# Forward pass of a small transformer with several attention kinds

A Trainium2 kernel in Tile, and a series of changes to it. Each change is traced through the code, then its result is given.

The kernel runs 256 tokens of width 1024 through feed-forward, attention and MLP blocks on one core. `plan` fixes the order of all weight pieces; `load` fetches up to `NRAW` pieces ahead on the sync queue, and `pump_one` either adds a piece into a modulation sum or splits it into a high part `wh` and a low part `wl`. Matmuls with weights take three products of these parts and the activations' parts into the PSUM banks of the tags `acc` and `mm`, with `start` on the first matmul of a bank. Side work such as `position_bias`, `scores` and `head` is written as generators that advance in steps between the main matmuls. The framework derives the waits between engines and DMAs from the tiles that each instruction reads and writes.

## The inputs

The reference program's inputs, by name, type and shape:

~~~text
x: float32 [1, 256, 1024]
c: float32 [1, 1024]
w_ada: float32 [1, 1024, 9216]
b_ada: float32 [1, 9216]
g_pre: float32 [1, 3, 1024]
g_post: float32 [1, 3, 1024]
w_ffn_gate: float32 [1, 2, 1024, 2816]
w_ffn_up: float32 [1, 2, 1024, 2816]
w_ffn_down: float32 [1, 2, 2816, 1024]
w_in: float32 [1, 1024, 3656]
g_kidx: float32 [1, 64]
rel_bias: float32 [32, 8]
g_out_a: float32 [1, 512]
g_out_b: float32 [1, 512]
w_out: float32 [1, 1024, 1024]
attn_norm_g_2: float32 [2, 1024]
w_qkv_a_2: float32 [1, 1024, 3072]
lambda_q1_2: float32 [1, 64]
lambda_k1_2: float32 [1, 64]
lambda_q2_2: float32 [1, 64]
lambda_k2_2: float32 [1, 64]
subln_g_2: float32 [1, 128]
w_o_a_2: float32 [1, 1024, 1024]
kv_in_norm_g_2: float32 [1024]
w_dkv_2: float32 [1024, 320]
kv_norm_g_2: float32 [256]
w_ukv_2: float32 [256, 2048]
w_dq_2: float32 [1, 1024, 384]
q_norm_g_2: float32 [1, 384]
w_uq_2: float32 [1, 384, 1536]
w_o_b_2: float32 [1, 1024, 1024]
mlp_norm_g_2: float32 [2, 1024]
w_up_2: float32 [2, 1024, 4096]
w_down_2: float32 [2, 4096, 1024]
final_norm_g_2: float32 [1024]
~~~

## The kernel

This version passes the check below. Parts that the changes do not touch are left out, as marked.

~~~python
import math
from contextlib import ExitStack
import numpy as np
import concourse.bass as bass
import concourse.tile as tile
from concourse import mybir
from concourse._compat import with_exitstack
F32 = mybir.dt.float32
F32R = mybir.dt.float32r
BF16 = mybir.dt.bfloat16
AF = mybir.ActivationFunctionType
ALU = mybir.AluOpType
PSUM = bass.MemoryType.PSUM
DRAM = bass.MemoryType.DRAM
P = 128
S = 256
D = 1024
KD = D // P
NFF = 2816 // P
NFF2 = 4096 // P
NEG = -1.0e30
TAKEN = -3.0e38
TOPK = 64
EPS = 1e-6
SUBLN_EPS = 1e-5
LAMBDA_INIT = 0.8 - 0.6 * math.exp(-0.0)
WI_SCALE = 512.0 ** -0.5
MLA_SCALE = 192.0 ** -0.5
BIASW = 384
NR = 7
NW = 7
NW2 = 5
NW3 = 4
AHEAD = NR - 2
RAWC = 1024
GRP = 6
GRPO = 3
MF = 3
RATE = (0.5, 1.0, 1.0, 0.5)
YS = 2
TR = 2
MIXA = (10, 20, 20)
MB = 6
LOS = {("dqk", 1, 0): "pool", ("woa", 6): "alt", ("wdkv", 0): "pool"}
LASTA = 256
# ... lines 46 to 50 left out
GSP = {2: 1, 8: 1}
LO0 = "pool"
YH = (1, 1, 1, 1, 1)
EACH = (1, 1, 1)
MG = 1
NF = 4
NRAW = 7
M0 = 7
SPARE = (3, 3)
MSP = (2, 0)
MLE = 1
TQ = 1
C_C = 0
C_GPRE = 8
C_GOUTA = 32
C_GOUTB = 36
C_ATT = 40
C_MLP = 56
C_KVIN = 72
C_KV = 80
C_QN = 82
C_SUB = 85
C_KIDX = 86
C_BADA = 87
NCOLS = 160
K_ID = 0
K_CM = 128
K_SM = 256
K_L = 384
K_ROPE = 512
NCONST = 768
def ffn_seq(M, start, grp, lead=0):
    ops, d = [], 0
    for m in range(start, M):
        ops.append(("up", m))
        for _ in range(0 if m < lead - 1 else 2 if m > start or not start else 0):
            if d < min(m, M - grp):
                ops.append(("dn", d))
# ... lines 89 to 93 left out
def plan():
    out = []
    def ffn(f, start, ada, rate):
        ada = list(ada)
        due = 0.0
        for op, m in ffn_seq(NFF, start, GRP) + [("dn", m) for m in range(NFF - GRP, NFF)]:
            keys = [("g", f, m), ("u", f, m)] if op == "up" else [("d", f, m)]
            for key in keys:
                out.append((key, 1024))
                due += rate
                while due >= 1.0 and ada:
                    out.append((ada.pop(0), 1024))
                    due -= 1.0
        assert not ada
    def mlp(l):
        for op, m in ffn_seq(NFF2, 0, GRP, MF) + [("dn", m) for m in range(NFF2 - GRP, NFF2)]:
            out.append((("up" if op == "up" else "dn", l, m), 1024))
    def chunk(j):
        return [("ada", j, k) for k in range(8)]
    for k in range(9):
        if k < 8:
            out += [(("ad0", k, 0), 1024), (("ad0", k, 1), 1024)]
        if k:
            out.append((("s0", k - 1, 1), M0 * P))
        if k < 8:
            out.append((("s0", k, 0), M0 * P))
    ffn(0, M0, chunk(2) + chunk(3) + chunk(4), RATE[0])
    mix = [(("kiva", k), 584) for k in range(8)]
    mix += [(("qi", m), 1024) for m in range(4)]
    for a, b in (("qa", "ka"), ("qb", "kb")):
        for m in range(4):
            mix += [((a, m), 1024), ((b, m), 1024)]
    mix += [(("vb", q), 1024) for q in range(4)]
    mix += [(("wout", k), 1024) for k in range(8)]
    ada = chunk(5) + chunk(6) + chunk(7)
    due = 0.0
    for i, p in enumerate(mix):
        out.append(p)
        due += 0.0 if i < MIXA[0] or MIXA[1] <= i < MIXA[2] else RATE[1] if i < MIXA[1] else RATE[2]
        while due >= 1.0 and ada:
            out.append((ada.pop(0), 1024))
            due -= 1.0
    assert not ada
    for q in range(4):
        out.append((("f2", q), 1024))
# ... lines 139 to 163 left out
def stream_offsets():
    off, res = 0, []
    for key, n in plan():
        res.append((key, n, off))
        off += P * n
    return res, off
def pack_stream(a):
# ... lines 171 to 176 left out
    def ktiles(w):
        return w.reshape(w.shape[0] // P, P, w.shape[1]).transpose(1, 0, 2)
    def piece(key):
        n = key[0]
        if n == "ad0":
            _, k, q = key
            w = a["w_ada"][0][512 * q:512 * q + 512]
            w = np.concatenate([w[:, P * k:P * k + P], w[:, D + P * k:D + P * k + P]], axis=1)
        elif n == "s0":
            _, k, q = key
            w = a["w_ffn_up" if q else "w_ffn_gate"][0, 0][P * k:P * k + P, :M0 * P]
# ... lines 188 to 248 left out
    def col(v):
        return v.reshape(-1, P).T
# ... lines 251 to 274 left out
def pack_onehot():
    u = np.arange(BIASW)
    n = np.maximum(255 - u, 0)
    nf = np.maximum(n, 1).astype(np.float32)
    large = 16 + (np.log(nf / np.float32(16)) / np.float32(math.log(8.0)) * np.float32(16)).astype(np.int32)
    b = np.where(n < 16, n, np.minimum(large, 31))
    return (np.arange(32)[:, None] == b[None, :]).astype(np.float32)
@with_exitstack
def model_kernel(ctx, tc, x, stream, cols, const, rows, bada, relb, onehot, out):
    nc = tc.nc
    act, dve, pool, pe = nc.scalar, nc.vector, nc.gpsimd, nc.tensor
    cp = ctx.enter_context(tc.tile_pool(name="cp", bufs=1))
    rawp = ctx.enter_context(tc.tile_pool(name="rawp", bufs=NRAW))
    whp = ctx.enter_context(tc.tile_pool(name="whp", bufs=NR))
    wlp = ctx.enter_context(tc.tile_pool(name="wlp", bufs=NR))
    bigp = ctx.enter_context(tc.tile_pool(name="bigp", bufs=6))
    wk = ctx.enter_context(tc.tile_pool(name="wk", bufs=2))
    sm = ctx.enter_context(tc.tile_pool(name="sm", bufs=24))
    dp = ctx.enter_context(tc.tile_pool(name="dp", bufs=1, space=DRAM))
    accp = ctx.enter_context(tc.tile_pool(name="accp", bufs=4, space=PSUM))
    mmp = ctx.enter_context(tc.tile_pool(name="mmp", bufs=4, space=PSUM))
    ctx.enter_context(tc.manual_schedule())
    def big(dt, name):
        return bigp.tile([P, 8, S], dt, tag="big", name=name)
    def w1k(name):
        return wk.tile([P, D], F32, tag="w1k", name=name, bufs=NW1)
    def w512(name):
        return wk.tile([P, 512], F32, tag="w512", name=name, bufs=NW)
    def w256(name):
        return wk.tile([P, S], F32, tag="w256", name=name, bufs=NW2)
    def w128(name):
        return wk.tile([P, P], F32, tag="w128", name=name, bufs=NW3)
    def f_tiles(F, m, M):
        if M - GRP <= m < M - GRP + 2:
            if m == M - GRP:
                F["x"] = wk.tile([P, D], F32R, tag="w1k", name="fx", bufs=NW1)
            c = 512 * (m - M + GRP)
            F[m] = F["x"][:, c:c + S], F["x"][:, c + S:c + 2 * S]
        else:
            F[m] = (wk.tile([P, S], F32R, tag="fh", name="fh", bufs=NF),
                    wk.tile([P, S], F32R, tag="fl", name="fl", bufs=NF))
    def junk(n):
        return wk.tile([P, 512], BF16, tag="junk", name="junk", bufs=1)[:, 0:n]
    def small(n=1):
        return sm.tile([P, 8], F32, tag="sm", name="sm")[:, 0:n]
    def abank():
        return accp.tile([P, 512], F32, tag="acc", name="acc")
    def bank():
        return mmp.tile([P, 512], F32, tag="mm", name="mm")
    def new_n():
        return big(F32R, "nh"), big(F32R, "nl")
    def new_acc():
        return [[abank() for _ in range(2)] for _ in range(2)]
    def tk(t):
        return slice(t * P, (t + 1) * P)
    cl = cp.tile([P, NCOLS], F32, name="cl")
    nc.sync.dma_start(cl, cols)
    h = [cp.tile([P, D], F32, name=f"h{t}") for t in range(2)]
    for i in range(2):
        nc.sync.dma_start(h[0][:, 512 * i:512 * i + 512], x[tk(0), 512 * i:512 * i + 512])
    kc = cp.tile([P, NCONST], F32, name="kc")
# ... lines 336 to 338 left out
    lamin = cp.tile([P, S], F32, name="lamin")
# ... lines 340 to 342 left out
    ones = cp.tile([P, P], F32, name="ones")
    pool.memset(ones, 1.0)
    onesr = cp.tile([P, P], F32R, name="onesr")
    pool.tensor_copy(onesr, ones)
    nones = cp.tile([P, P], F32, name="nones")
    pool.memset(nones, -1.0)
    nhalf = cp.tile([P, 4], F32, name="nhalf")
    pool.memset(nhalf, -0.5)
    identb = cp.tile([P, P], BF16, name="identb")
    cmaskb = cp.tile([P, P], BF16, name="cmaskb")
    smaskb = cp.tile([P, P], BF16, name="smaskb")
    bz = cp.tile([P, D], F32, name="bz")
    pool.memset(bz, 0.0)
    nc.sync.dma_start(bz[0:1, :], bada[2:3, :])
    rb = cp.tile([32, 8], F32, name="rb")
    oh = w512("oh")[0:32, 0:BIASW]
    def late_constants():
        nc.scalar.dma_start(kc[:, P:NCONST], const[:, P:NCONST])
        nc.gpsimd.dma_start(rb, relb)
        nc.gpsimd.dma_start(oh, onehot)
        nc.gpsimd.dma_start(lamin, rows[:, 4096:4352].broadcast_to([P, S]))
    items, _ = stream_offsets()
    st = {"i": 0, "l": 0, "w": 0, "rel": 0, "lo": "dve", "ahead": AHEAD}
    tiles = {}
    ada_acc = {}
    ada_end = {}
    bg = []
    def load(key, n, off):
        raw = w1k("raw0") if key[0] == "ad0" else rawp.tile([P, RAWC], F32, tag="raw", name="raw")
        nc.sync.dma_start(raw[:, 0:n], stream[off:off + P * n].rearrange("(p w) -> p w", p=P))
        return raw[:, 0:n]
    def ada_item(key, raw):
        if key[0] == "ad0":
            _, k, q = key
            if q == 0:
                ada_acc["a"] = [w256("ada0"), w256("ada1")]
            for j in range(4):
                a = ada_acc["a"][j % 2]
                c = sc[:, 4 * q + j:4 * q + j + 1]
                r = raw[:, j * 2 * P:(j + 1) * 2 * P]
                if q == 0 and j < 2:
                    dve.tensor_scalar(a, r, c, None, op0=ALU.mult)
                else:
                    dve.scalar_tensor_tensor(a, r, c, a, op0=ALU.mult, op1=ALU.add)
            return
        _, j, k = key
        if k == 0:
            ada_acc[j] = w1k("ada")
        a = ada_acc[j]
        c = sc[:, k:k + 1]
        if k == 0 and j % 3 < 2:
            dve.tensor_scalar(a, raw, c, None, op0=ALU.mult)
        else:
            dve.scalar_tensor_tensor(a, raw, c, a if k else bz, op0=ALU.mult, op1=ALU.add)
        if k == 1 and j in (2, 5):
            nc.sync.dma_start(bz[0:1, :], bada[j + 3:j + 4, :])
        if k == 7:
            bg.append(ada_end[j](j, a))
            if j == 4:
                st["lo"] = "dve"
    raws = []
    def pump_one():
        while st["l"] < min(st["i"] + NRAW, len(items)):
            raws.append(load(*items[st["l"]]))
            st["l"] += 1
        key, n, _ = items[st["i"]]
        raw = raws[st["i"]]
        st["i"] += 1
        if key[0] in ("ada", "ad0"):
            ada_item(key, raw)
            return
        st["lo"] = LOS.get(key, st["lo"])
        if spare and st["w"] - st["rel"] - extra() >= NR:
            b = spare.pop().rearrange("p a b -> p (a b)")
            wh, wl = b[:, 0:RAWC], b[:, RAWC:2 * RAWC]
            spared.add(st["w"])
        else:
            wh = whp.tile([P, RAWC], F32R, tag="wh", name="wh")
            wl = wlp.tile([P, RAWC], F32R, tag="wl", name="wl")
        act.activation(wh[:, 0:n], raw, AF.Copy)
        c = n * {"dve": 8, "alt": 4, "pool": 0}.get(st["lo"], st["lo"]) // 8
        for e, a, b in ((dve, 0, c), (pool, c, n)):
            m = (a + b + 1) // 2 if b - a > 512 and e is pool else b
            for u, v in ((a, m), (m, b)):
                if v > u:
                    e.tensor_tensor(wl[:, u:v], raw[:, u:v], wh[:, u:v].bitcast(F32), op=ALU.subtract)
        st["w"] += 1
        tiles[key] = (wh, wl)
    spare, spared = [], set()
    def extra():
        return sum(i >= st["rel"] for i in spared)
    def pump(ahead=None):
        ahead = st["ahead"] if ahead is None else ahead
        while st["i"] < len(items):
            if items[st["i"]][0][0] not in ("ada", "ad0") and st["w"] >= st["rel"] + ahead + extra():
                if not spare or ahead < NR:
                    break
            pump_one()
    def pump_n(n):
        for _ in range(n):
            if st["i"] < len(items) and (spare or st["w"] < st["rel"] + NR + extra()):
                pump_one()
    def weights(*key):
        while key not in tiles:
            pump_one()
        return tiles[key]
    pending = []
# ... lines 450 to 459 left out
    def begin(g):
        if next(g, StopIteration) is not StopIteration:
            bg.append(g)
    def done(rate=2):
        st["rel"] += 1
        tick(rate)
    def mm(o, l, r, start=False):
        pe.matmul(o, l, r, start=start, stop=True, skip_group_check=True)
    def mode_a(o, w, c0, n, k, first):
        (wh, wl), (nh, nl) = w, n
        mm(o, wh[:, c0:c0 + P], nh[:, k, :], start=first)
        mm(o, wh[:, c0:c0 + P], nl[:, k, :])
        mm(o, wl[:, c0:c0 + P], nh[:, k, :])
    def mode_b(os, xh, xl, w, c0, N, first):
        wh, wl = w
        for j, o in enumerate(os):
            mm(o, xh, wh[:, c0 + j * N:c0 + j * N + N], start=first)
        for j, o in enumerate(os):
            mm(o, xh, wl[:, c0 + j * N:c0 + j * N + N])
        for j, o in enumerate(os):
            mm(o, xl, wh[:, c0 + j * N:c0 + j * N + N])
    def down(acc, x_, w, first):
        for t in range(2):
            mode_b(acc[t], x_[0][:, tk(t)], x_[1][:, tk(t)], w, 0, 512, first)
    class Tail:
        def __init__(self, acc, ws, xs, nspare=0, upfront=NR):
            self.acc, self.ws, self.xs, self.gone = acc, ws, xs, {}
            spare.extend(big(F32R, "spare") for _ in range(nspare))
            pump_n(upfront)
        def one(self, j, t, nn, part=slice(0, 512), own=None):
            x_, (wh, wl) = self.xs[j], self.ws[j]
            c = slice(512 * nn + part.start, 512 * nn + part.stop)
            o = (self.acc[t][nn] if own is None else own)[:, part]
            mm(o, x_[0][:, tk(t)], wh[:, c], start=own is not None and j == 0)
            mm(o, x_[0][:, tk(t)], wl[:, c])
            mm(o, x_[1][:, tk(t)], wh[:, c])
        def go(self, t, nn, a=0, b=None):
            b = len(self.ws) if b is None else b
            a, self.gone[t, nn] = max(a, self.gone.get((t, nn), 0)), b
            for j in range(a, b):
                self.one(j, t, nn)
                if (t, nn) == (1, 1):
                    st["rel"] += 1
        def t1(self, a=0, b=None, apart=False):
            js = range(a, len(self.ws) if b is None else b)
            for j, nn in [(j, nn) for nn in range(2) for j in js] if apart else [(j, nn) for j in js for nn in range(2)]:
                self.one(j, 1, nn)
                if nn:
                    st["rel"] += 1
    def rsqrt(o, v):
        pool.tensor_tensor(o, v, nhalf[:, 0:v.shape[-1]], op=ALU.pow)
    def square_sum(p_, n, acc_, scale=None):
        act.activation(junk(p_.shape[-1]), p_, AF.Square, scale=1.0 / math.sqrt(n) if scale is None else scale,
                       accum_out=acc_)
    def inv_rms(ss, eps=EPS):
        v = small()
        if ss.shape[-1] == 2:
            dve.tensor_scalar(v, ss[:, 0:1], ss[:, 1:2], eps, op0=ALU.add, op1=ALU.add)
        else:
            dve.tensor_scalar(v, ss, eps, None, op0=ALU.add)
        r = small()
        rsqrt(r, v)
        return r
    def rms_of(parts, n, eps=EPS):
        ss = small(len(parts))
        for i, p_ in enumerate(parts):
            square_sum(p_, n, ss[:, i:i + 1])
        return inv_rms(ss, eps)
    def half(t, i):
        return h[t][:, i * 512:(i + 1) * 512]
    def transposes(src, n):
        tp = bank()
        for j in range(n):
            pe.transpose(tp[:, j * P:(j + 1) * P], src[:, j * P:(j + 1) * P], ident)
        return tp
    def gsplit(dh, dl, tp, g):
        act.activation(dh, tp, AF.Copy, scale=g)
        dve.scalar_tensor_tensor(dl, tp, g, dh.bitcast(F32), op0=ALU.mult, op1=ALU.subtract)
    def gsplits(dh, dl, tp, gcol):
        nb = dh.shape[1]
        for j in range(nb):
            act.activation(dh[:, j, :], tp[:, j * P:(j + 1) * P], AF.Copy, scale=cl[:, gcol + j:gcol + j + 1])
        for j in range(nb):
            dve.scalar_tensor_tensor(dl[:, j, :], tp[:, j * P:(j + 1) * P], cl[:, gcol + j:gcol + j + 1],
                                     dh[:, j, :].bitcast(F32), op0=ALU.mult, op1=ALU.subtract)
    def mod(i, k, y2, tp, on_act):
        a, b = ac_a[:, i, k:k + 1], ac_b[:, i, k:k + 1]
        if on_act:
            act.activation(y2, tp, AF.Identity, scale=a, bias=b)
        else:
            dve.tensor_scalar(y2, tp, a, b, op0=ALU.mult, op1=ALU.add)
    def evac_gain(n, t, hf, tp, gcol):
        gsplits(n[0][:, 4 * hf:4 * hf + 4, tk(t)], n[1][:, 4 * hf:4 * hf + 4, tk(t)], tp, gcol + 4 * hf)
    class Post:
        def __init__(self, acc, G, t):
            self.acc, self.G, self.t = acc[t], G, t
            self.ss, self.u = small(2), [None, None]
        def sq(self, nn):
            square_sum(self.acc[nn], D, self.ss[:, nn:nn + 1])
        def u_(self, nn):
            self.u[nn] = w512("u")
            dve.tensor_tensor(self.u[nn], self.acc[nn], self.G[:, nn * 512:(nn + 1) * 512], op=ALU.mult)
        def a(self, nn):
            self.sq(nn)
            self.u_(nn)
        def b(self):
            self.r = inv_rms(self.ss)
        def c(self, nn):
            hs = half(self.t, nn)
            dve.scalar_tensor_tensor(hs, self.u[nn], self.r, hs, op0=ALU.mult, op1=ALU.add)
    class Pre1:
        def __init__(self, i, n, t):
            self.i, self.n, self.t, self.ss = i, n, t, small(2)
            self.y, self.tp = [None, None], [None, None]
        def stat(self, hf):
            square_sum(half(self.t, hf), D, self.ss[:, hf:hf + 1])
        def r_(self):
            self.r = inv_rms(self.ss)
        def yy(self, hf, on_act):
            self.y[hf] = w512("y")
            if on_act:
                act.activation(self.y[hf], half(self.t, hf), AF.Copy, scale=self.r)
            else:
                dve.tensor_scalar(self.y[hf], half(self.t, hf), self.r, None, op0=ALU.mult)
        def T(self, hf):
            self.tp[hf] = transposes(self.y[hf], 4)
        def M(self, a=0, b=8):
            if a == 0:
                self.y2 = [w512("y2").rearrange("p (a b) -> p a b", a=4) for _ in range(2)]
            for k in range(a, b):
                mod(self.i, k, self.y2[k // 4][:, k % 4, :], self.tp[k // 4][:, k % 4 * P:k % 4 * P + P], k >= 4)
        def E(self, hf, eng):
            dh, dl = (x_[:, 4 * hf:4 * hf + 4, tk(self.t)] for x_ in self.n)
            act.activation(dh, self.y2[hf], AF.Copy)
            eng.tensor_tensor(dl, self.y2[hf], dh.bitcast(F32), op=ALU.subtract)
# ... lines 595 to 644 left out
        def T(t, hf):
            return transposes(half(t, hf), 4)
        def E(t, hf, tp, i=0):
            if i < len(pres):
                n, g = pres[i]
                evac_gain(n, t, hf, tp, g)
        def stat(t, hf):
            if stats is not None:
                square_sum(half(t, hf), D, stats[:, 2 * t + hf:2 * t + hf + 1])
# ... lines 654 to 690 left out
        def e11(pre):
            for n_, g in pre:
                for i in range(2):
                    k = slice(4 + 2 * i, 6 + 2 * i)
                    gsplits(n_[0][:, k, tk(1)], n_[1][:, k, tk(1)], last[i], g + 4 + 2 * i)
# ... lines 696 to 700 left out
        def T(t):
            return [transposes(half(t, hf), 4) for hf in range(2)]
        def E(t, tps):
            for hf in range(2):
                evac_gain(n, t, hf, tps[hf], g)
# ... lines 706 to 722 left out
    sc = cp.tile([P, 8], F32, name="sc")
    act.activation(sc, cl[:, C_C:C_C + 8], AF.Silu)
    ac_a = cp.tile([P, 3, 8], F32, name="ac_a")
    ac_b = cp.tile([P, 3, 8], F32, name="ac_b")
    bp1 = cp.tile([P, 72], F32, name="bp1")
    G = {}
# ... lines 729 to 742 left out
    def ada_gate(j, a):
# ... lines 744 to 746 left out
        if j in GSP:
            yield
            ah, al = (wk.tile([P, D], F32R, tag="w1k", name=x_, bufs=NW1) for x_ in ("ah", "al"))
# ... lines 750 to 753 left out
        g = wk.tile([P, D], F32, tag="G", name="G", bufs=1)
# ... lines 755 to 768 left out
    def swiglu(ps, fh, fl):
        sg = w256("sg")
        act.activation(sg, ps[:, 0:S], AF.Silu)
        dve.tensor_tensor(sg, sg, ps[:, S:2 * S], op=ALU.mult)
        def split():
            act.activation(fh, sg, AF.Copy)
            dve.tensor_tensor(fl, sg, fh.bitcast(F32), op=ALU.subtract)
        return split
    class Ffn2:
        def __init__(self, n):
            self.n, self.ps, self.F, self.sg = n, [None, None], {}, [None, None]
        def mul(self, t, qs):
            if self.ps[t] is None:
                self.ps[t] = bank()
            for q in qs:
                proj_b(self.ps, ("f2",), self.n, q, 512, 2, (t,))
                if t:
                    st["rel"] += 1
                if t and q < 3:
                    tick()
        def act(self, t):
            sg = self.sg[t] = w256("sg")
            ps = self.ps[t]
            act.activation(sg, ps[:, 0:S], AF.Silu)
            dve.tensor_tensor(sg, sg, ps[:, S:2 * S], op=ALU.mult)
        def out(self, t):
            F = self.F
# ... lines 796 to 804 left out
    def ffn_steps(f, n, start, F, acc, ps0=None):
        for op, m in ffn_seq(NFF, start, GRP):
            if op == "up":
                ps = ps0 if m == start and ps0 is not None else bank()
                for c, name in ((0, "g"), (S, "u")):
                    w = weights(name, f, m)
                    for k in range(8):
                        mode_a(ps[:, c:c + S], w, k * P, n, k, k == 0 and c == 0)
                    if c:
                        f_tiles(F, m, NFF)
# ... lines 815 to 819 left out
            else:
                down(acc, F[m], weights("d", f, m), m == 0)
                done()
        last = range(NFF - GRP, NFF)
        return Tail(acc, [weights("d", f, m) for m in last], [F[m] for m in last], SPARE[f])
    def start_ffn():
        n = new_n()
# ... lines 827 to 832 left out
        tps = []
        for t in range(2):
            r = inv_rms(ss[t])
            ys = [w512("y") for _ in range(2)]
            for hf in range(2):
                if t:
                    act.activation(ys[hf], half(t, hf), AF.Copy, scale=r)
                else:
                    dve.tensor_scalar(ys[hf], half(t, hf), r, None, op0=ALU.mult)
            tps += [transposes(ys[hf], 4) for hf in range(2)]
        pump_one()
        pump_one()
        for i, tp in enumerate(tps):
            act.activation(yT[:, 4 * (i % 2):4 * (i % 2) + 4, tk(i // 2)], tp.rearrange("p (a b) -> p a b", a=4), AF.Copy)
        acc = [abank() for _ in range(4)] + [bank() for _ in range(M0 - 4)]
        red = [None]
        def reduce_():
            ps = red[0] = bank()
            for i in range(2):
                a = ada_acc["a"][i]
                mm(ps[:, 0:1], a[:, 0:P], ones[:, 0:1], start=(i == 0))
                mm(ps[:, 2:3], a[:, P:2 * P], ones[:, 0:1])
        def modulated(k):
            ps = red[0]
            dve.tensor_tensor(ac_b[:, 0, k:k + 1], ps[:, 0:1], cl[:, C_BADA + k:C_BADA + k + 1], op=ALU.add)
            dve.scalar_tensor_tensor(ac_a[:, 0, k:k + 1], ps[:, 2:3], bp1[:, 8 + k:9 + k], cl[:, C_GPRE + k:C_GPRE + k + 1],
                                     op0=ALU.add, op1=ALU.mult)
            y2 = w256("y2")
            act.activation(y2, yT[:, k, :], AF.Identity, scale=ac_a[:, 0, k:k + 1], bias=ac_b[:, 0, k:k + 1])
            act.activation(n[0][:, k, :], y2, AF.Copy)
            dve.tensor_tensor(n[1][:, k, :], y2, n[0][:, k, :].bitcast(F32), op=ALU.subtract)
        def first(k, q):
            w = weights("s0", k, q)
            for m in range(M0):
                mode_a(acc[m][:, q * S:q * S + S], w, m * P, n, k, k == 0 and q == 0)
            st["rel"] += 1
        def pump_s(lo):
            st["lo"] = lo
            pump_one()
        pump_s("pool")
        reduce_()
        modulated(0)
        for k in range(8):
            if k < 7:
                pump_one()
                pump_one()
            pump_s(LO0)
            if k < 7:
                pump_s("pool")
            first(k, 0)
            if k < 7:
                reduce_()
                modulated(k + 1)
            else:
                st["lo"] = "alt"
                pump_one()
                pump_one()
            first(k, 1)
        late_constants()
        Fh, Fl = big(F32R, "Fh"), big(F32R, "Fl")
        F = {m: (Fh[:, m, :], Fl[:, m, :]) for m in range(M0)}
        ps = bank()
        split = None
        for m in list(range(4, M0)) + list(range(4)):
            split, before = swiglu(acc[m], *F[m]), split
            if before:
                before()
            if st["w"] < st["rel"] + AHEAD:
                pump_one()
        split()
        return n, F, ps
    def mlp(l, tail, add, next_rr):
        n = new_n()
        F = {}
        first_ps = [bank() for _ in range(0)]
        def up(m, ps, ks, w):
            for k in ks:
                mode_a(ps[:, 0:S], w, k * P, n, k, k == 0)
        def relu2(m, ps):
            f_tiles(F, m, NFF2)
            rl, ff = w256("rl"), w256("ff")
            act.activation(rl, ps[:, 0:S], AF.Relu)
            dve.tensor_tensor(ff, rl, rl, op=ALU.mult)
            def split():
                act.activation(F[m][0], ff, AF.Copy)
                dve.tensor_tensor(F[m][1], ff, F[m][0].bitcast(F32), op=ALU.subtract)
            return split
        pb = {}
        def chunk(m, ks):
            if m not in pb:
                pb[m] = bank()
            up(m, pb[m], ks, weights("up", l, m))
        enter_block2(tail, add, [(n, C_MLP + 8 * l)],
                     [lambda: [chunk(m, (0, 1, 2, 3)) for m in range(MF - MG)],
                      lambda: [chunk(m, (0, 1, 2, 3)) for m in range(MF - MG, MF)]], None, 0, EACH)
        sps = []
        for m in range(MF):
# ... lines 930 to 937 left out
        for _ in range(MF):
            done()
        st["lo"] = "dve"
        rr = []
        for t in range(2):
            r = rms_of([half(t, 0), half(t, 1)], D)
            r2 = cp.tile([P, 1], F32, name=f"r2_{l}_{t}")
# ... lines 945 to 947 left out
        for op, m in ffn_seq(NFF2, 0, GRP, MF):
            if op == "up":
                if m < MF:
                    continue
                ps = bank()
                up(m, ps, range(8), weights("up", l, m))
                sp = relu2(m, ps)
                done()
                sp()
            else:
                down(acc, F[m], weights("dn", l, m), m == 0)
                done()
        st["lo"] = "alt"
        last = range(NFF2 - GRP, NFF2)
        tail = Tail(acc, [weights("dn", l, m) for m in last], [F[m] for m in last], MSP[l])
        def add_out(t, nn, part=slice(0, 512), own=None):
            hs = half(t, nn)[:, part]
            dve.scalar_tensor_tensor(hs, (acc[t][nn] if own is None else own)[:, part], rr[t], hs, op0=ALU.mult, op1=ALU.add)
        return tail, add_out
    def position_bias(biasT):
        for _ in range(12):
            yield
        for d, s_ in ((identb, ident), (cmaskb, cmask), (smaskb, kc[:, K_SM:K_SM + P])):
            pool.tensor_copy(d, s_)
        ps = bank()
        mm(ps[0:8, 0:BIASW], rb, oh, start=True)
        v = w512("biasv")[0:8, 0:BIASW]
        dve.tensor_copy(v, ps[0:8, 0:BIASW])
        scr = dp.tile([8, P, BIASW], F32, name="scr")
        nc.gpsimd.dma_start(scr, v.unsqueeze(1).broadcast_to([8, P, BIASW]))
        for _ in range(6):
            yield
        flat = scr.rearrange("h p u -> h (p u)")[:, 127:127 + P * (BIASW - 1)]
        nc.gpsimd.dma_start(biasT, flat.rearrange("h (p u) -> p h u", u=BIASW - 1)[:, :, 0:S])
    def proj_b(ps, name, n, q, N, per, ts, rel=True):
        w = weights(*name, q)
        for t in ts:
            for kk in range(per):
                k = per * q + kk
                mode_b([ps[t][:, 0:N]], n[0][:, k, tk(t)], n[1][:, k, tk(t)], w, N * kk, N, k == 0)
    BLK = ((1, 0, S), (0, S, P))
    def mixers(tail, acc0, biasT):
        n = new_n()
        nh, nl = n
        A, B = [None, None], [None, None]
        def kiva(k, t):
            w = weights("kiva", k)
            if A[t] is None:
                A[t], B[t] = abank(), abank()
            mode_b([A[t][:, 0:292], B[t][:, 0:292]], nh[:, k, tk(t)], nl[:, k, tk(t)], w, 0, 292, k == 0)
        G5 = G5A
        def mid(a, b):
            for k in range(a, b):
                kiva(k, 0)
        enter_block1(tail, acc0, G[0], 1, n, (lambda: mid(0, G4), lambda: mid(G4, G5)),
                     lambda: act.preload_act_table_set("natural_log_exp_and_others"), *EL1)
        st["lo"] = "alt"
        for k in range(G5):
            kiva(k, 1)
# ... lines 1007 to 1014 left out
        kiT = cp.tile([P, S], F32, name="kiT")
        wis = [cp.tile([P, 8], F32, name=f"wi{t}") for t in range(2)]
        def keys():
# ... lines 1018 to 1028 left out
            yield
            tp = bank()
            for t in range(2):
                pe.transpose(tp[:, tk(t)], kd[t], ident)
            act.activation(kiT, tp[:, 0:S], AF.Copy, scale=cl[:, C_KIDX:C_KIDX + 1])
        begin(keys())
        st["rel"] += 8 - G5
        pump()
        qiT = w1k("qiT").rearrange("p (a b) -> p a b", a=4)
        z = [w256("z0"), w256("z1")]
        dve.memset(z[1][:, 0:P], 0.0)
        dve.tensor_copy(z[0][:, 0:P], cmask)
        dve.tensor_copy(z[1][:, P:S], cmask)
        selb = [cp.tile([P, S], BF16, name=f"selb{t}") for t in range(2)]
        def scores(m):
            rls = []
            for j in range(2):
                pr = slice(64 * j, 64 * j + 64)
                ps = bank()
                for t, c0, W in BLK:
                    mm(ps[:, c0:c0 + W], qiT[pr, m, tk(t)], kiT[pr, 0:W], start=(t == 1))
                rl = w512("rl")
                act.activation(rl[:, 0:3 * P], ps[:, 0:3 * P], AF.Relu)
                rls.append(rl)
            for j in range(2):
                for t, c0, W in BLK:
                    dve.scalar_tensor_tensor(z[t][:, 0:W], rls[j][:, c0:c0 + W], wis[t][:, 2 * m + j:2 * m + j + 1],
                                             z[t][:, 0:W], op0=ALU.mult, op1=ALU.add)
            if m == 3:
                bg.append(topk())
            return
            yield
        def topk():
            st["lo"] = "pool"
            for i in range(TOPK // 8):
                m8 = [small(8) for _ in range(2)]
                for t in (1, 0):
                    W = P * (t + 1)
                    dve.max(m8[t], z[t][:, 0:W])
                for t in (1, 0):
                    W = P * (t + 1)
                    dve.match_replace(out=z[t][:, 0:W], in_to_replace=m8[t], in_values=z[t][:, 0:W], imm_value=TAKEN)
                if i % TR == TR - 1:
                    yield
            st["lo"] = "alt"
            yield
            for t in (1, 0):
                W = P * (t + 1)
                sel = w256("sel")
                dve.tensor_scalar(sel[:, 0:W], z[t][:, 0:W], TAKEN, NEG, op0=ALU.not_equal, op1=ALU.mult)
                if t == 1:
                    dve.tensor_copy(selb[t][:, 0:P], sel[:, 0:P])
                dve.tensor_tensor(selb[t][:, W - P:W], sel[:, W - P:W], cmask, op=ALU.add)
            for _ in range(YS):
                yield
            flags["sel"] = True
        for m in range(4):
            ps = abank() if m else bank()
            w = weights("qi", m)
            for k in range(8):
                mode_a(ps[:, 0:S], w, k * P, n, k, k == 0)
            act.activation(qiT[:, m, :], ps[:, 0:S], AF.Copy)
            done()
            bg.append(scores(m))
        oa = w1k("oa")
        n_done = {"a": 0}
        def mix_out(parts, gcol, d):
# ... lines 1096 to 1105 left out
            for t in range(2):
                tp = transposes(ys[t], 4)
                gsplits(d[:, 0:4, tk(t)], d[:, 4:8, tk(t)], tp, gcol)
            flags[gcol] = True
        def dsa_pair(m):
            qk = flags["qa", m]
            rsum = small(4)
            es = []
            for j in range(2):
                hd = 2 * m + j
                pr = slice(64 * j, 64 * j + 64)
                ps = abank()
                s = w512("s")
# ... lines 1119 to 1241 left out
    def rope_tabs(t, r, name):
        cs = cp.tile([P, 2, 64], F32, name=name)
        dve.tensor_scalar(cs.rearrange("p a b -> p (a b)"), kc[:, K_ROPE + P * t:K_ROPE + P * t + P], r, None,
                          op0=ALU.mult)
        return cs
    ROPE_E = pool
    EPE = pool
    def rope(o, ps, nh_, cs):
        t1 = w512("t1")[:, 0:64 * nh_].rearrange("p (a b) -> p a b", b=64)
        t2 = w512("t2")[:, 0:64 * nh_].rearrange("p (a b) -> p a b", b=64)
        src = ps.rearrange("p (a b) -> p a b", b=64)
        dve.tensor_tensor(t1, src, cs[:, 0:1, :].broadcast_to([P, nh_, 64]), op=ALU.mult)
        for a, b in ((0, 32), (32, 0)):
            dve.tensor_tensor(t2[:, :, a:a + 32], src[:, :, b:b + 32], cs[:, 1:2, a:a + 32].broadcast_to([P, nh_, 32]),
                              op=ALU.mult)
        ROPE_E.tensor_tensor(o.rearrange("p (a b) -> p a b", b=64), t1, t2, op=ALU.add)
    def softmax_bank(s, ps, su):
        nm = small(2)
        for t, c0, W in BLK:
            dve.tensor_reduce(nm[:, t:t + 1], ps[:, c0:c0 + W], axis=mybir.AxisListType.X, op=ALU.max, negate=True)
        for t, c0, W in BLK:
            act.activation(s[:, c0:c0 + W], ps[:, c0:c0 + W], AF.Exp, bias=nm[:, t:t + 1], accum_out=su[t])
    nlam = cp.tile([P, 1], F32, name="nlam")
    def lambdas():
        jk = w128("ljk")[:, 0:64]
        d, e = small(2), small(2)
        for i in range(2):
            dve.tensor_tensor_reduce(out=jk, in0=lamin[:, 128 * i:128 * i + 64], in1=lamin[:, 128 * i + 64:128 * i + 128],
                                     scale=1.0, scalar=0.0, op0=ALU.mult, op1=ALU.add, accum_out=d[:, i:i + 1])
        act.activation(e, d, AF.Exp)
        dve.scalar_tensor_tensor(nlam, e[:, 1:2], -LAMBDA_INIT, e[:, 0:1], op0=ALU.add, op1=ALU.subtract)
    def diff_attention(tail, add):
        n = new_n()
        ps0 = [None, None]
        def t0_pieces(qs):
            if ps0[0] is None:
                ps0[0] = abank()
            for q in qs:
                proj_b(ps0, ("dqk", 0), n, q, 512, 2, (0,))
        rr, tabs = [], []
        rk = [cp.tile([P, 1], F32, name=f"rd{t}") for t in range(2)]
        def aside(t):
# ... lines 1284 to 1290 left out
            dve.tensor_copy(rk[t], r)
        enter_diff(tail, add, n, C_ATT, (lambda: t0_pieces((0, 1, 2)), lambda: t0_pieces((3,))), aside)
        ps0[1] = abank()
        st["lo"] = "alt"
        flags = {}
        QKs = {}
        oT = []
        def qk_finish(j, ps):
            QK = w1k("QK").rearrange("p (a b) -> p a b", a=4)
            ros = []
            for t in range(2):
                ro = w512("ro")
                rope(ro, ps[t], 8, tabs[t])
                ros.append(ro)
                yield
            yield
            for t in range(2):
                tp = transposes(ros[t], 4).rearrange("p (a b) -> p a b", a=4)
                act.activation(QK[:, 0:2, tk(t)], tp[:, 0:2, :], AF.Copy, scale=0.125)
                act.activation(QK[:, 2:4, tk(t)], tp[:, 2:4, :], AF.Copy)
            yield
            QKs[j] = QK
        def head(hd):
            QK, c = QKs[hd // 2], hd % 2
            su = small(4)
            e = []
            for j in range(2):
                pr = slice(64 * j, 64 * j + 64)
                ps = bank()
                s = w512("s")
                for t, c0, W in BLK:
                    mm(ps[:, c0:c0 + W], QK[pr, c, tk(t)], QK[pr, 2 + c, 0:W], start=(t == 1))
                    mm(ps[:, c0 + W - P:c0 + W], identb, cmaskb)
                softmax_bank(s, ps, [su[:, 2 * j + t:2 * j + t + 1] for t in range(2)])
# ... lines 1325 to 1329 left out
            dve.scalar_tensor_tensor(cf, su[:, 0:2], nlam, inv[:, 2:4], op0=ALU.mult, op1=ALU.mult)
            for t, c0, W in BLK:
                cc = slice(c0, c0 + W)
                dve.scalar_tensor_tensor(e[0][:, cc], e[1][:, cc], cf[:, t:t + 1], e[0][:, cc], op0=ALU.mult, op1=ALU.add)
            for _ in range(YH[1]):
# ... lines 1335 to 1338 left out
            for _ in range(YH[2]):
                yield
            while ("v", hd // 4) not in flags:
                yield
            op = bank()
            ec = slice(hd * P, (hd + 1) * P)
            mm(op[:, 0:P], aT[:, S:S + P], v[:, 0, ec], start=True)
            mm(op[:, P:S], aT[:, 0:P], v[:, 0, ec])
            mm(op[:, P:S], aT[:, P:S], v[:, 1, ec])
            rsm, ss, va_, r, rf = small(2), small(2), small(2), small(2), small(2)
            dve.tensor_scalar(rsm, inv[:, 0:2], 1.0 / math.sqrt(128.0), None, op0=ALU.mult)
            for t in range(2):
                square_sum(op[:, tk(t)], 128, ss[:, t:t + 1], scale=rsm[:, t:t + 1])
            EPE.tensor_scalar(va_, ss, SUBLN_EPS, None, op0=ALU.add)
            rsqrt(r, va_)
# ... lines 1354 to 1361 left out
            for _ in range(YH[3]):
                yield
            tp = bank()
            for t in range(2):
                pe.transpose(tp[:, tk(t)], ys[t], ident)
            gsplit(oT[0][:, hd, :], oT[1][:, hd, :], tp[:, 0:S], cl[:, C_SUB:C_SUB + 1])
            flags["o", hd] = True
        for hd in range(8):
            pending.append((lambda hd=hd: hd // 2 in QKs, head_lazy(head, hd)))
        for q in range(4):
            proj_b(ps0, ("dqk", 0), n, q, 512, 2, (1,))
# ... lines 1373 to 1391 left out
    def head_lazy(f, hd):
        g = f(hd)
        yield from g
# ... lines 1395 to 1411 left out
        def add(t, nn):
            hs = half(t, nn)
            dve.tensor_tensor(hs, acc[t][nn], hs, op=ALU.add)
        return tail, add
    def latent_attention(tail, add):
        n2, n1 = new_n(), new_n()
        kps = []
        def kv_down(qs):
            if not kps:
                kps.extend(abank() for _ in range(2))
            for q in qs:
                proj_b(kps, ("wdkv",), n2, q, 320, 2, (0, 1))
# ... lines 1424 to 1435 left out
        ev = cp.tile([P, 2], F32, name="ev")
        rm = cp.tile([P, 2], F32, name="rm")
        enter_block2(tail, add, [(n2, C_KVIN), (n1, C_ATT + 8)], [lambda: kv_down((0, 1)), kv_rest], stats, MLE)
        flags = {}
        krT = cp.tile([P, S], F32, name="krT")
# ... lines 1441 to 1463 left out
        def kr_a():
            tabs.extend(rope_tabs(t, rm[:, t:t + 1], f"ropb{t}") for t in range(2))
            for t in range(2):
                kr = w128("kr")
                rope(kr[:, 0:64], kps[t][:, 256:320], 1, tabs[t])
                pool.tensor_copy(kr[:, 64:128], kr[:, 0:64])
                krs.append(kr)
        def kr_b():
            tp = bank()
            for t in range(2):
                pe.transpose(tp[:, tk(t)], krs[t], ident)
            act.activation(krT, tp[:, 0:S], AF.Copy)
# ... lines 1476 to 1610 left out
    def f2_out():
        yield
        f2.out(1)
# ... lines 1614 to 1617 left out
    def add_post(t, nn):
        p[t].a(nn)
        if nn == 1:
            p[t].b()
            p[t].c(0)
            p[t].c(1)
# ... lines 1624 to 1668 left out
def kernel(**inputs):
# ... lines 1670 to 1686 left out
    args = [nc.dram_tensor(k, v.shape, mybir.dt.from_np(v.dtype), kind="ExternalInput").ap() for k, v in arrays.items()]
    args.append(nc.dram_tensor("out_0_dram", (S, D), F32, kind="ExternalOutput").ap())
# ... lines 1689 to 1693 left out
~~~

## The check

Each version is built for the chip and then run in the instruction-level simulator with its race detector on. The run must end, and the outputs must be finite and agree with the reference within bounds. A version can fail by a data race (a PSUM bank conflict among them), a semaphore race, a deadlock, NaN or inf, wrong values, a read of memory that it has not written, or a refusal by the build. The simulator fills memory that was never written with NaN and refuses most reads of bytes that still belong to an earlier tile. Tile gives a tile its slot at its first write; tiles of one tag take their slots in the order in which the code first writes them, while other ready work may be reordered; a deadlock over slots is found when the kernel is built.

## Change 1, to the kernel above

~~~diff
--- before.py
+++ after.py
@@ -110,13 +110,16 @@
             out.append((("up" if op == "up" else "dn", l, m), 1024))
     def chunk(j):
         return [("ada", j, k) for k in range(8)]
-    for k in range(9):
-        if k < 8:
-            out += [(("ad0", k, 0), 1024), (("ad0", k, 1), 1024)]
-        if k:
-            out.append((("s0", k - 1, 1), M0 * P))
-        if k < 8:
-            out.append((("s0", k, 0), M0 * P))
+    for k in range(2):
+        out += [(("ad0", k, 0), 1024), (("ad0", k, 1), 1024)]
+        if k == 0:
+            out.append((("s0", 0, 0), M0 * P))
+    for k in range(8):
+        out.append((("s0", k, 1), M0 * P))
+        if k < 6:
+            out += [(("ad0", k + 2, 0), 1024), (("ad0", k + 2, 1), 1024)]
+        if k < 7:
+            out.append((("s0", k + 1, 0), M0 * P))
     ffn(0, M0, chunk(2) + chunk(3) + chunk(4), RATE[0])
     mix = [(("kiva", k), 584) for k in range(8)]
     mix += [(("qi", m), 1024) for m in range(4)]
@@ -375,13 +378,13 @@
         if key[0] == "ad0":
             _, k, q = key
             if q == 0:
-                ada_acc["a"] = [w256("ada0"), w256("ada1")]
+                ada_acc["a"] = w256("ada")
+            a = ada_acc["a"]
             for j in range(4):
-                a = ada_acc["a"][j % 2]
                 c = sc[:, 4 * q + j:4 * q + j + 1]
                 r = raw[:, j * 2 * P:(j + 1) * 2 * P]
-                if q == 0 and j < 2:
-                    dve.tensor_scalar(a, r, c, None, op0=ALU.mult)
+                if q == 0 and j == 0:
+                    act.activation(a, r, AF.Copy, scale=c)
                 else:
                     dve.scalar_tensor_tensor(a, r, c, a, op0=ALU.mult, op1=ALU.add)
             return
@@ -845,14 +848,18 @@
         for i, tp in enumerate(tps):
             act.activation(yT[:, 4 * (i % 2):4 * (i % 2) + 4, tk(i // 2)], tp.rearrange("p (a b) -> p a b", a=4), AF.Copy)
         acc = [abank() for _ in range(4)] + [bank() for _ in range(M0 - 4)]
+        sums = [ada_acc["a"]]
         red = [None]
-        def reduce_():
-            ps = red[0] = bank()
-            for i in range(2):
-                a = ada_acc["a"][i]
-                mm(ps[:, 0:1], a[:, 0:P], ones[:, 0:1], start=(i == 0))
-                mm(ps[:, 2:3], a[:, P:2 * P], ones[:, 0:1])
-        def modulated(k):
+        def ada_half():
+            pump_one()
+            if sums[-1] is not ada_acc["a"]:
+                sums.append(ada_acc["a"])
+        def reduce_(k):
+            ps, a = bank(), sums[k]
+            red[0] = ps
+            mm(ps[:, 0:1], a[:, 0:P], ones[:, 0:1], start=True)
+            mm(ps[:, 2:3], a[:, P:2 * P], ones[:, 0:1])
+        def coefficients(k):
             ps = red[0]
             dve.tensor_tensor(ac_b[:, 0, k:k + 1], ps[:, 0:1], cl[:, C_BADA + k:C_BADA + k + 1], op=ALU.add)
             dve.scalar_tensor_tensor(ac_a[:, 0, k:k + 1], ps[:, 2:3], bp1[:, 8 + k:9 + k], cl[:, C_GPRE + k:C_GPRE + k + 1],
@@ -860,31 +867,36 @@
             y2 = w256("y2")
             act.activation(y2, yT[:, k, :], AF.Identity, scale=ac_a[:, 0, k:k + 1], bias=ac_b[:, 0, k:k + 1])
             act.activation(n[0][:, k, :], y2, AF.Copy)
+            return y2
+        def low(k, y2):
             dve.tensor_tensor(n[1][:, k, :], y2, n[0][:, k, :].bitcast(F32), op=ALU.subtract)
         def first(k, q):
-            w = weights("s0", k, q)
-            for m in range(M0):
-                mode_a(acc[m][:, q * S:q * S + S], w, m * P, n, k, k == 0 and q == 0)
+            wh, wl = weights("s0", k, q)
+            for a, b in ((wh, n[0]), (wh, n[1]), (wl, n[0])):
+                for m in range(M0):
+                    mm(acc[m][:, q * S:q * S + S], a[:, m * P:m * P + P], b[:, k, :],
+                       start=k == 0 and q == 0 and a is wh and b is n[0])
             st["rel"] += 1
-        def pump_s(lo):
-            st["lo"] = lo
+        st["lo"] = "dve"
+        reduce_(0)
+        y2 = coefficients(0)
+        low(0, y2)
+        pump_one()
+        ada_half()
+        ada_half()
+        for k in range(8):
             pump_one()
-        pump_s("pool")
-        reduce_()
-        modulated(0)
-        for k in range(8):
-            if k < 7:
-                pump_one()
-                pump_one()
-            pump_s(LO0)
-            if k < 7:
-                pump_s("pool")
             first(k, 0)
             if k < 7:
-                reduce_()
-                modulated(k + 1)
+                reduce_(k + 1)
+                if k < 6:
+                    ada_half()
+                y2 = coefficients(k + 1)
+                if k < 6:
+                    ada_half()
+                low(k + 1, y2)
+                pump_one()
             else:
-                st["lo"] = "alt"
                 pump_one()
                 pump_one()
             first(k, 1)
@@ -973,12 +985,15 @@
         mm(ps[0:8, 0:BIASW], rb, oh, start=True)
         v = w512("biasv")[0:8, 0:BIASW]
         dve.tensor_copy(v, ps[0:8, 0:BIASW])
-        scr = dp.tile([8, P, BIASW], F32, name="scr")
-        nc.gpsimd.dma_start(scr, v.unsqueeze(1).broadcast_to([8, P, BIASW]))
+        scr = dp.tile([8, BIASW], F32, name="scr")
+        nc.scalar.dma_start(scr, v)
         for _ in range(6):
             yield
-        flat = scr.rearrange("h p u -> h (p u)")[:, 127:127 + P * (BIASW - 1)]
-        nc.gpsimd.dma_start(biasT, flat.rearrange("h (p u) -> p h u", u=BIASW - 1)[:, :, 0:S])
+        wide = dp.tile([P, 8 * BIASW], F32, name="wide")
+        nc.scalar.dma_start(wide, scr.rearrange("h u -> (h u)").unsqueeze(0).broadcast_to([P, 8 * BIASW]))
+        for _ in range(2):
+            yield
+        nc.scalar.dma_start(biasT, bass.AP(wide.tensor, wide.offset + P - 1, [[8 * BIASW - 1, P], [BIASW, 8], [1, S]]))
     def proj_b(ps, name, n, q, N, per, ts, rel=True):
         w = weights(*name, q)
         for t in ts:
~~~

The change reorders the `ad0` and `s0` pieces and their pumping, keeps one `ada` accumulator per block in `sums`, regroups the matmuls of `first`, and builds `biasT` through `scr` and `wide`. Two things are to be checked: whether `sums[k]` holds both `ad0` halves of block `k` when `reduce_(k)` reads it, and whether the `bass.AP` read of `wide` is ordered after its write and addresses the right elements.

The new stream begins with `ad0` 0/0, 0/1, `s0` 0/0, `ad0` 1/0, 1/1, `s0` 0/1, `ad0` 2/0, 2/1, `s0` 1/0. Two `pump_one()` calls complete block 0 before `sums = [ada_acc["a"]]`. One more call takes `s0` 0/0, and two `ada_half()` calls take block 1; only `q == 0` makes a new tile, so `sums` grows once per block. Step k, for k up to 5, pumps `s0` k/1, runs `reduce_(k + 1)`, then takes both halves of block k + 2 and `s0` k+1/0. Each `sums[k]` is therefore complete one step before its read, up to block 7, which step 5 brings.

The hand-built pattern reads element 127 + 3071p + 384h + u = 3072p + 384h + (127 - p + u). That is row p, head h and a column from 0 to 382 of 384, so it stays inside its head. The pattern carries `wide.tensor`, the tile that the broadcast DMA writes, so the read waits for that write. The Trainium skill's "DMA: Bandwidth & Descriptors" says that the full completion count means that the data has landed.

Verdict: it passes the check.

Result: the version passed the check.

## Change 2, to the kernel above

~~~diff
--- before.py
+++ after.py
@@ -1306,7 +1306,7 @@
             yield
             for t in range(2):
                 tp = transposes(ros[t], 4).rearrange("p (a b) -> p a b", a=4)
-                act.activation(QK[:, 0:2, tk(t)], tp[:, 0:2, :], AF.Copy, scale=0.125)
+                act.activation(QK[:, 0:2, tk(t)], tp[:, 0:2, :], AF.Copy, scale=-0.125)
                 act.activation(QK[:, 2:4, tk(t)], tp[:, 2:4, :], AF.Copy)
             yield
             QKs[j] = QK
~~~

The change sets the scale with which `qk_finish` copies the first two blocks of each transpose into `QK[:, 0:2]` to -0.125 instead of 0.125. Two things are to be checked: whether the scores that `head` forms from `QK[:, 0:2]` and `QK[:, 2:4]` reach `softmax_bank` with the reference's sign, and whether adding `cmaskb` to those scores still excludes the masked columns.

`transposes(ros[t], 4)` yields four blocks. Blocks 0 and 1 go to `QK[:, 0:2]` with the new factor, blocks 2 and 3 to `QK[:, 2:4]` with none. `head` multiplies `QK[pr, c, tk(t)]` by `QK[pr, 2 + c, 0:W]` over 64 rows, for which 1/8 is the usual positive scale. With -0.125 each product is -s, where the reference has s. `softmax_bank` subtracts the row maximum and applies `AF.Exp`, so the weights become proportional to exp(-s). Two allowed columns with scores 2 and 0 should weigh 0.88 and 0.12; they now weigh 0.12 and 0.88. Both values of j are negated alike, and `nlam` and `cf` act only after the exponential, so nothing restores the sign.

The mask enters by its own matmul, `mm(ps[:, c0 + W - P:c0 + W], identb, cmaskb)`, whose operands do not hold the factor. It is added without `start` to columns just written, so masked columns stay excluded. The order of the allowed columns is what is reversed, in all eight heads, and the attention output is wrong.

Verdict: it gives wrong values.

Result: the version gave wrong values.

~~~text
output 0 (1, 256, 1024): relative error 1.253e+00 (under 2e-2 is asked for); farthest at (0, 48, 128): 10.794724464416504 for -35.394832611083984
~~~

## Change 3, on top of change 1

~~~diff
--- before.py
+++ after.py
@@ -985,15 +985,12 @@
         mm(ps[0:8, 0:BIASW], rb, oh, start=True)
         v = w512("biasv")[0:8, 0:BIASW]
         dve.tensor_copy(v, ps[0:8, 0:BIASW])
-        scr = dp.tile([8, BIASW], F32, name="scr")
-        nc.scalar.dma_start(scr, v)
+        scr = dp.tile([8, P, BIASW], F32, name="scr")
+        nc.gpsimd.dma_start(scr, v.unsqueeze(1).broadcast_to([8, P, BIASW]))
         for _ in range(6):
             yield
-        wide = dp.tile([P, 8 * BIASW], F32, name="wide")
-        nc.scalar.dma_start(wide, scr.rearrange("h u -> (h u)").unsqueeze(0).broadcast_to([P, 8 * BIASW]))
-        for _ in range(2):
-            yield
-        nc.scalar.dma_start(biasT, bass.AP(wide.tensor, wide.offset + P - 1, [[8 * BIASW - 1, P], [BIASW, 8], [1, S]]))
+        flat = scr.rearrange("h p u -> h (p u)")[:, 127:127 + P * (BIASW - 1)]
+        nc.gpsimd.dma_start(biasT, flat.rearrange("h (p u) -> p h u", u=BIASW - 1)[:, :, 0:S])
     def proj_b(ps, name, n, q, N, per, ts, rel=True):
         w = weights(*name, q)
         for t in ts:
~~~

The change makes `position_bias` write a `scr` of shape `[8, P, BIASW]` with a broadcast DMA and read `biasT` from a skewed view of it, both on the gpsimd queue, without `wide`. Two things are to be checked: whether `flat` gives each partition and head the `S` elements that `biasT` needs, and whether the read of `scr` waits for its whole write.

The write copies the 384 values of each head of `v` into 128 rows, so `scr[h, p, c]` is `v[h, c]` for every p. `flat` starts at 127 and takes 128 * 383 = 49024 of a head's 49152 elements, the last at 49150. Split by 383, element (p, h, u) lies at 127 + 383p + u = 384p + (127 - p + u). With p up to 127 and u up to 255 the column runs from 0 to 382, so it stays in row p. `pack_onehot` gives column c the distance 255 - c, floored at 0, here 128 + p - u, which is that of query 128 + p from key u. Each partition and head gets its 256 elements.

The write names each of the 8 * 128 * 384 destination elements once; only its source repeats, which "DMA: Bandwidth & Descriptors" of the Trainium skill allows. `flat` is a view of the tile `scr`, so the second DMA is recorded as a reader of what the first writes and waits for its completion. The shared gpsimd queue and the six yields are not what orders them.

Verdict: it passes the check.

Result: the version passed the check.

## Change 4, on top of change 1

~~~diff
--- before.py
+++ after.py
@@ -110,16 +110,13 @@
             out.append((("up" if op == "up" else "dn", l, m), 1024))
     def chunk(j):
         return [("ada", j, k) for k in range(8)]
-    for k in range(2):
-        out += [(("ad0", k, 0), 1024), (("ad0", k, 1), 1024)]
-        if k == 0:
-            out.append((("s0", 0, 0), M0 * P))
-    for k in range(8):
-        out.append((("s0", k, 1), M0 * P))
-        if k < 6:
-            out += [(("ad0", k + 2, 0), 1024), (("ad0", k + 2, 1), 1024)]
-        if k < 7:
-            out.append((("s0", k + 1, 0), M0 * P))
+    for k in range(9):
+        if k < 8:
+            out += [(("ad0", k, 0), 1024), (("ad0", k, 1), 1024)]
+        if k:
+            out.append((("s0", k - 1, 1), M0 * P))
+        if k < 8:
+            out.append((("s0", k, 0), M0 * P))
     ffn(0, M0, chunk(2) + chunk(3) + chunk(4), RATE[0])
     mix = [(("kiva", k), 584) for k in range(8)]
     mix += [(("qi", m), 1024) for m in range(4)]
~~~

The change puts the `ad0` and `s0` pieces in `plan` into a loop of nine steps and leaves the pumping in `start_ffn` as it is. Two things are to be checked: whether `sums[k + 1]` is the tile of block `k + 1` with both halves added when `reduce_(k + 1)` reads it, and whether the `s0` pieces pumped ahead of `first` fit the `wh` and `wl` slots.

The stream now begins `ad0` 0/0, 0/1, `s0` 0/0, `ad0` 1/0, 1/1, `s0` 0/1, 1/0, `ad0` 2/0, 2/1, `s0` 1/1, 2/0. Before the loop, block 0, `s0` 0/0 and block 1 are pumped, and `sums` has two tiles. In step k up to 5 the first `pump_one()` takes `s0` k/1. After `reduce_(k + 1)`, the first `ada_half()` takes `s0` k+1/0 and appends nothing, because `ada_acc["a"]` is unchanged. The second takes `ad0` k+2/0 and appends its new tile, and the closing `pump_one()` adds k+2/1. The next step's `reduce_` thus finds that tile at its index with both halves added. Step 6 reads block 7 and pumps `s0` 6/1 and 7/0.

At the start of step k one `s0` piece is held, k/0; k/1 makes two. `first(k, 0)` gives one back, k+1/0 makes two again, and `first(k, 1)` leaves one. Step 7 holds `s0` 7/1 and the next two pieces, three in all. `whp` and `wlp` have `NR` = 7 slots each.

Verdict: it passes the check.

Result: the version passed the check.

## Change 5, to the kernel above

~~~diff
--- before.py
+++ after.py
@@ -110,13 +110,16 @@
             out.append((("up" if op == "up" else "dn", l, m), 1024))
     def chunk(j):
         return [("ada", j, k) for k in range(8)]
-    for k in range(9):
-        if k < 8:
-            out += [(("ad0", k, 0), 1024), (("ad0", k, 1), 1024)]
-        if k:
-            out.append((("s0", k - 1, 1), M0 * P))
-        if k < 8:
-            out.append((("s0", k, 0), M0 * P))
+    for k in range(2):
+        out += [(("ad0", k, 0), 1024), (("ad0", k, 1), 1024)]
+        if k == 0:
+            out.append((("s0", 0, 0), M0 * P))
+    for k in range(8):
+        out.append((("s0", k, 1), M0 * P))
+        if k < 6:
+            out += [(("ad0", k + 2, 0), 1024), (("ad0", k + 2, 1), 1024)]
+        if k < 7:
+            out.append((("s0", k + 1, 0), M0 * P))
     ffn(0, M0, chunk(2) + chunk(3) + chunk(4), RATE[0])
     mix = [(("kiva", k), 584) for k in range(8)]
     mix += [(("qi", m), 1024) for m in range(4)]
~~~

The change reorders the `ad0` and `s0` pieces in `plan` and leaves the calls in `start_ffn` that pump them as they are. Two things are to be checked: whether `ada_acc["a"]` holds both halves of block `k + 1`, and of no other, when `reduce_` reads it ahead of `modulated(k + 1)`, and whether each `s0` piece is pumped by the time `first` asks `weights` for it.

The new stream runs `ad0` 0/0, 0/1, `s0` 0/0, `ad0` 1/0, 1/1, `s0` 0/1, `ad0` 2/0, 2/1, `s0` 1/0, 1/1, `ad0` 3/0. `start_ffn` pumps three pieces before its loop. Step 0 then pumps four: `ad0` 1/0 and 1/1, `s0` 0/1 by `pump_s(LO0)`, and by `pump_s("pool")` the next item, which is `ad0` 2/0. That piece has `q == 0`, so `ada_item` replaces `ada_acc["a"]` with two new tiles holding half of block 2. `reduce_()` reads `ada_acc["a"]` after this, and `modulated(1)` builds column 1 of `ac_a` and `ac_b` from them.

Step k pumps `ad0` k+1/1, `s0` k/0, k/1 and `ad0` k+2/0 for k from 1 to 5, so the fault repeats: blocks 1 to 6 take half of the following block's sum. Only blocks 0 and 7 are right.

Each `s0` k/0 and k/1 is pumped before `first` in step k, and step 6 brings 6/0, 6/1 and 7/0, so the weights are in place. They multiply wrongly modulated activations in six of eight blocks, and the output is wrong.

Verdict: it gives wrong values.

Result: the version gave wrong values.

~~~text
output 0 (1, 256, 1024): relative error 7.439e-01 (under 2e-2 is asked for); farthest at (0, 39, 930): -16.750314712524414 for 15.764420509338379
~~~
